# A change to a kernel

A Trainium2 kernel in raw Bass. Each change is traced through the code before it is run; then its result is given, and at the end why.

## The inputs

From the reference program:

~~~python
D_MODEL = 1024
BATCH = 1
SEQ = 512
DEPTH = 2
DEC_BATCH = 8
DEC_SEQ = 1
PAST_LEN = 4096
PAGE_SIZE = 128
GDN_HEADS = D_MODEL // 128
GDN_DK = 128
GDN_DV = 128
GDN_DIM = GDN_HEADS * GDN_DK
CONV_W = 4
GDN_CHUNK = 64
GDN_IN = 4 * GDN_DIM + 2 * GDN_HEADS
MLA_HEADS = D_MODEL // 128
Q_LORA = D_MODEL // 2
KV_LORA = D_MODEL // 4
NOPE_DIM = 128
ROPE_DIM = 64
QK_DIM = NOPE_DIM + ROPE_DIM
V_DIM = 128
MLA_IN = Q_LORA + KV_LORA + ROPE_DIM
ROPE_THETA = 10000.0
ATTN_BLOCK = 128
SOFTMAX_SCALE = QK_DIM ** -0.5
PEER_HEADS = 8
N_KEYS = 128
N_EXPERTS = N_KEYS * N_KEYS
PEER_TOPK = 16
PEER_QDIM = 256
PEER_HALF = PEER_QDIM // 2
PEER_BLOCK = 128
EPS = 1e-6
N_GDN = (DEPTH + 1) // 2
N_MLA = DEPTH // 2
kernel_name = 'hybrid_gdn_mla_peer_step'
~~~

The reference program's inputs, by name, type and shape:

~~~text
x_prompt: float32 [1, 512, 1024]
x_sample: float32 [8, 1, 1024]
cache_latent: float32 [1, 320, 128, 256]
cache_krope: float32 [1, 320, 128, 64]
cache_kscale: float32 [1, 320, 128, 8]
page_table: int32 [8, 32]
state_ssm: float32 [1, 8, 8, 128, 128]
state_conv: float32 [1, 8, 3, 3072]
norm_mix: float32 [2, 1024]
norm_ffn: float32 [2, 1024]
gdn_w_in: float32 [1, 1024, 4112]
gdn_conv_w: float32 [1, 4, 3072]
gdn_a_log: float32 [1, 8]
gdn_dt_bias: float32 [1, 8]
gdn_out_norm: float32 [1, 128]
gdn_w_out: float32 [1, 1024, 1024]
mla_w_in: float32 [1, 1024, 832]
mla_cq_norm: float32 [1, 512]
mla_ckv_norm: float32 [1, 256]
mla_w_uq: float32 [1, 512, 1536]
mla_q_norm: float32 [1, 192]
mla_k_norm: float32 [1, 192]
mla_w_uk: float32 [1, 256, 8, 128]
mla_w_uv: float32 [1, 256, 8, 128]
mla_w_out: float32 [1, 1024, 1024]
peer_w_q: float32 [2, 1024, 2048]
peer_sub_keys: float32 [2, 8, 2, 128, 128]
peer_u: float32 [2, 16384, 1024]
peer_v: float32 [2, 16384, 1024]
~~~

## The kernel

This version passes the check below. Parts that the changes do not touch are left out, as marked.

~~~python
from contextlib import ExitStack
import concourse.bass as bass
from concourse import mybir
ALU = mybir.AluOpType
ACT = mybir.ActivationFunctionType
AX = mybir.AxisListType
F32 = mybir.dt.float32
U32 = mybir.dt.uint32
ds = bass.ds
P = 128
D = 1024
KD = D // P
# ... lines 13 to 15 left out
ROWS = SEQ + NS
H = 8
# ... lines 18 to 21 left out
QL, KL, RD = 512, 256, 64
QK = HD + RD
MIN = QL + KL + RD
PAST = 4096
PAGE = 128
PER = PAST // P
GRP = PAGE // PER
TOPK = 16
NK = 128
# ... lines 31 to 34 left out
C_ID, C_ONE, C_UP, C_STRICT, C_NEG, C_LEVEL = 0, 1, 2, 3, 4, 5
# ... lines 36 to 48 left out
class Core:
    def __init__(self, nc, ctx, ins, outs):
        self.nc, self.ctx, self.i, self.o = nc, ctx, ins, outs
# ... lines 52 to 56 left out
        self.const = self.sbuf(ctx, "const", [P, N_CONST, P])
        self.ident = self.const[:, C_ID, :]
        self.ones = self.const[:, C_ONE, :]
        self.eps = self.sbuf(ctx, "eps", [P, 1])[:, 0:1]
    def sbuf(self, ctx, name, shape, dtype=F32):
        self.n += 1
        return ctx.enter_context(self.nc.sbuf_tensor(f"{name}_{self.n}", shape, dtype))
    def psum(self, ctx, name, shape):
        self.n += 1
        return ctx.enter_context(self.nc.psum_tensor(f"{name}_{self.n}", shape, F32))
class Marks:
    def __init__(self, core, prefix, **per):
        self.core, self.per = core, per
        self.sems = {n: core.nc.alloc_semaphore(f"{prefix}_{n}_{core.phase}") for n in per}
        core.phase += 1
    def __getitem__(self, name):
        return self.sems[name]
    def at(self, name, i, k):
        return self.sems[name], i * self.per[name] + k
    def __enter__(self):
        return self
    def __exit__(self, *error):
        if error[0] is None:
            self.core.nc.clear_and_free_semaphores(list(self.sems.values()))
            self.core.nc.all_engine_barrier()
def rows_of(core, t):
    return (core.x[:, t, :], P) if t < NT else (core.xs[:, :], NS)
def norm(core, gain, xn, xns, xnT):
    nc = core.nc
    T = NT + 1
# ... lines 87 to 143 left out
def part(tile, n, width):
    dims = " ".join("abcd"[:len(tile.shape) - 1])
    flat = tile[:].rearrange(f"p {dims} -> p ({dims})") if len(tile.shape) > 2 else tile
    return flat[:, ds(n * width, width)]
def gdn_in(core, xnT, F, Fs, taps, ba):
    nc = core.nc
    W = 4
    NC, PAD = KINDS * H, CW - 1
    PART = ROWS // 2
    with Marks(core, "gdn", **{f"landed{w}": 16 for w in range(W)}, small=48, made=1, raw=1, sraw=1, kept=1, conved=1, silu=1,
# ... lines 154 to 160 left out
        inp = core.sbuf(ctx, "inp", [P, 2, PAD + ROWS])
# ... lines 162 to 249 left out
def gdn_gate(core, ba, cols, srep, gout):
    nc = core.nc
    N = NT * H
    with Marks(core, "gate", inp=32, step=17, acts=6, summed=2) as s, ExitStack() as ctx:
        inp, step, acts, summed = (s[n] for n in ("inp", "step", "acts", "summed"))
# ... lines 255 to 262 left out
        psum = core.psum(ctx, "sums", [P, 3, 2 * H * NS])
# ... lines 264 to 287 left out
                def then(ins):
                    ins.then_inc(step, 1)
                    n[0] += 1
                    dve.wait_ge(step, n[0])
# ... lines 292 to 354 left out
def gdn_seq(core, F, cols, gout):
# ... lines 356 to 359 left out
    def flat(tile):
        return tile[:, :, :].rearrange("p t c -> p (t c)")
# ... lines 362 to 364 left out
    with Marks(core, "seq", rowed=8, staged=2, summed=2, diff=4, decay=4, masks=4, normed=6, signed=2,
# ... lines 366 to 376 left out
        T, U, X = two("T"), two("U"), two("X")
        S = two("S", (P, NT + 1, P))
# ... lines 379 to 381 left out
        with nc.Block() as block:
# ... lines 383 to 404 left out
            def _(act):
                with act.Fori(0, H // 2) as i:
# ... lines 407 to 424 left out
                    for a in range(2):
                        after(act, at("o_made", i, 2 * (NT - 1) + a + 1))
                        act.activation(X[a][:, :, :], pC[a][:, :, :], ACT.Square).then_inc(s["o_square"], 1)
# ... lines 428 to 431 left out
            def _(pe):
# ... lines 433 to 440 left out
                with pe.Fori(0, H // 2) as i:
                    for a in range(2):
# ... lines 443 to 446 left out
                        pe.matmul(flat(pD[a]), core.ones, flat(rq[a]), start=True, stop=True).then_inc(s["summed"], 1)
                    for a in range(2):
# ... lines 449 to 453 left out
                        turn(pB[a], vT[a]).then_inc(s["turned"], 1)
                    for j in range(LV):
# ... lines 456 to 463 left out
                        for a in range(2):
                            after(pe, at("joined_out", i, 2 * j + a + 1))
                            each(pB[a], X[a], U[a]).then_inc(s["stepped"], 1)
# ... lines 467 to 488 left out
            def _(dve):
                with dve.Fori(0, H // 2) as i:
# ... lines 491 to 496 left out
                    for a in range(2):
                        h = 2 * i + a
                        after(dve, at("summed", i, a + 1), at("o_turned", i, 0))
                        dve.tensor_tensor(flat(kT[a]), part(F, h + H, SEQ), flat(pC[a]), ALU.mult).then_inc(s["normed"], 1)
                        dve.tensor_tensor(flat(qT[a]), part(F, h, SEQ), flat(pD[a]), ALU.mult).then_inc(s["normed"], 1)
# ... lines 502 to 504 left out
                        dve.scalar_tensor_tensor(flat(nA[a]), flat(pB[a]), -1.0, flat(X[a]), ALU.mult, ALU.mult).then_inc(s["signed"], 1)
                    for a in range(2):
# ... lines 507 to 513 left out
                        dve.tensor_tensor(U[a][:, :, :], U[a][:, :, :], mask(C_ID), ALU.add).then_inc(s["seeded"], 1)
# ... lines 515 to 518 left out
                    for j in range(LV):
                        for a in range(2):
                            after(dve, at("stepped", i, 2 * j + a + 1))
                            dve.tensor_tensor(U[a][:, :, :], pB[a][:, :, :], U[a][:, :, :], ALU.add).then_inc(s["grown"], 1)
                    for t in range(NT):
# ... lines 524 to 526 left out
                        for a in range(2):
                            after(dve, at("s_made", i, 2 * t + a + 1), at("stored", i, 0))
                            if t == 0:
                                dve.tensor_copy(S[a][:, 1, :], pD[a][:, 0, :]).then_inc(s["state"], 1)
                            else:
                                after(dve, at("state", i, 2 * (t - 1) + a + 1))
                                dve.scalar_tensor_tensor(S[a][:, t + 1, :], S[a][:, t, :], part(cols, 2 * i + a + (5 * NT * H + t * H), 1),
                                                         pD[a][:, t, :], ALU.mult, ALU.add).then_inc(s["state"], 1)
                    for a in range(2):
                        after(dve, at("o_square", i, a + 1))
                        dve.tensor_reduce(st[a][:, 0, :], X[a][:, :, :], AX.X, ALU.add).then_inc(s["o_stat"], 1)
                        after(dve, at("o_stat", i, 3 * a + 1))
                        dve.tensor_scalar(st[a][:, 1, :], st[a][:, 0, :], 1.0 / HD, EPS, ALU.mult, ALU.add).then_inc(s["o_stat"], 1)
# ... lines 540 to 544 left out
                    for a in range(2):
                        h = 2 * i + a
                        after(dve, at("o_turned", i, a + 1))
                        dve.scalar_tensor_tensor(part(F, h, SEQ), flat(pA[a]), gout[:, 0:1], part(F, h + 3 * H, SEQ), ALU.mult, ALU.mult).then_inc(s["gated"], 1)
            @block.sync
            def _(sp):
                with sp.Fori(0, H // 2) as i:
                    for a in range(2):
                        after(sp, at("state", i, 2 * (NT - 1) + a + 1))
                        sp.dma_start(core.o["ssm_p"][ds(2 * i + a, 1), :, :].rearrange("o k v -> (o k) v"), S[a][:, NT, :]).then_inc(s["stored"], 16)
                sp.wait_ge(s["stored"], 16 * H)
def gdn_dec(core, Fs, srep, gout, os):
    nc = core.nc
    G, N = 4, H * NS
    with Marks(core, "dec", square=3, sums=2, root=2, prep=7, staged=4, landed0=16, landed1=16, u_made=2, tmp=6,
# ... lines 560 to 572 left out
        pS = core.psum(ctx, "pS", [P, 2 * N])
        pU = [core.psum(ctx, "pU", [P, G, P]) for _ in range(2)]
        pO = [core.psum(ctx, "pO", [P, G]) for _ in range(2)]
# ... lines 576 to 578 left out
        with nc.Block() as block:
            @block.sync
            def _(sp):
                def states(i, a):
                    sp.dma_start(S0[a][:, :, :], core.i["state_ssm"][ds((2 * i + a) * G, G), :, :].rearrange("j k v -> k j v")).then_inc(s[f"landed{a}"], 16)
                def turn(i, last):
                    for a in range(2):
# ... lines 586 to 588 left out
                        sp.dma_start(core.o["ssm_s"][ds((2 * i + a) * G, G), :, :].rearrange("j k v -> k j v"), S1[a][:, :, :]).then_inc(s["stored"], 16)
# ... lines 590 to 596 left out
            def _(act):
                act.activation(sq[:, :], f[:, 0:2 * N], ACT.Square).then_inc(s["square"], 1)
                act.wait_ge(s["sums"], 1)
                act.activation(sq[:, :], pS[:, :], ACT.Sqrt, bias=core.eps).then_inc(s["root"], 1)
                act.wait_ge(s["prep"], 5)
                with act.Fori(0, N // G // 2) as i:
                    for a in range(2):
                        apart(act, at("u_made", i, 0))
                        act.activation(nk4[a][:, :], part(nkb, 2 * i + a, G), ACT.Copy).then_inc(s["staged"], 1)
                        act.activation(bv4[a][:, :], part(bv, 2 * i + a, G), ACT.Copy).then_inc(s["staged"], 1)
                    for a in range(2):
                        after(act, at("o_made", i, a + 1))
                        act.activation(part(o, 2 * i + a, G), pO[a][:, :], ACT.Copy).then_inc(s["o_out"], 1)
# ... lines 610 to 614 left out
            def _(pe):
                pe.wait_ge(s["square"], 1)
                pe.matmul(pS[:, :], core.ones, sq[:, :], start=True, stop=True).then_inc(s["sums"], 1)
# ... lines 618 to 631 left out
                pe.matmul(pS[:, 0:N], core.ones, sq[:, 0:N], start=True, stop=True).then_inc(s["sums"], 1)
            @block.vector
            def _(dve):
# ... lines 635 to 642 left out
                with dve.Fori(0, N // G // 2) as i:
                    for a in range(2):
# ... lines 645 to 647 left out
                        dve.tensor_tensor(S1[a][:, :, :], S0[a][:, :, :],
                                          srep[:, 1, :][:, ds(g * G, G)].rearrange("p (j o) -> p j o", o=1).to_broadcast([P, G, P]), ALU.mult).then_inc(s["tmp"], 1)
                        after(dve, at("tmp", i, 3 * a + 2))
                        dve.tensor_tensor(S1[a][:, :, :], S1[a][:, :, :], t1[a][:, :, :], ALU.add).then_inc(s["tmp"], 1)
                dve.wait_ge(s["sums"], 2)
                dve.tensor_scalar(sq[:, 0:N], pS[:, 0:N], 1.0 / HD, EPS, ALU.mult, ALU.add).then_inc(s["post"], 1)
# ... lines 654 to 659 left out
def out_proj(core, rows, weight):
# ... lines 661 to 663 left out
    with Marks(core, "out", landed0=16, landed1=16, made=1, added=1) as s, ExitStack() as ctx:
        w = core.sbuf(ctx, "w", [P, KD, D])
        bank = [core.psum(ctx, "bank", [P, HALF]) for _ in range(B)]
        with nc.Block() as block:
# ... lines 668 to 684 left out
            def _(dve):
                for c in range(2):
                    for t in range(NT + 1):
# ... lines 688 to 691 left out
                        dve.tensor_tensor(x, bank[j % B][:n, :], x, ALU.add).then_inc(s["added"], 1)
# ... lines 693 to 712 left out
        self.pick = sb(ctx, "pick", [n, 2, TOPK])
# ... lines 714 to 716 left out
def top_k(dve, s, name, v, k, scores, counting, index, half):
    n = k.n
    done = [TOP_HALF * half]
    def step(ins):
        ins.then_inc(s[name], 1)
        done[0] += 1
    def then(ins):
        step(ins)
        apart(dve, s.at(name, v, done[0]))
    def best(lots):
        for values, numbers, data, rest in lots:
            last = dve.max(values[:, 0:8], data)
            (then if data is lots[-1][2] else step)(last)
        for values, numbers, data, rest in lots:
            step(dve.max_index(numbers[:, 0:8], values[:, 0:8], data))
        for values, numbers, data, rest in lots:
            last = dve.match_replace(rest, values[:, 0:8], data, -3.0e38)
            (then if data is lots[-1][2] else step)(last)
        for values, numbers, data, rest in lots:
            last = dve.max(values[:, 8:16], rest)
            (then if data is lots[-1][2] else step)(last)
        for values, numbers, data, rest in lots:
# ... lines 739 to 755 left out
        last = dve.tensor_tensor(k.hit[:, p, :, :], wide(k.tabf[:, p, :]),
                                 counting[:n, :].rearrange("p (o b) -> p o b", o=1).to_broadcast([n, TOPK, TOPK]), ALU.is_equal)
        (then if p else step)(last)
    for p in range(2):
        last = dve.tensor_tensor(k.hit[:, p, :, :], k.hit[:, p, :, :], k.sif[:, p:p + 1, :].to_broadcast([n, TOPK, TOPK]), ALU.mult)
# ... lines 761 to 764 left out
def peer(core, xn, xns, xnT, weight, keys, uv):
# ... lines 766 to 769 left out
    with Marks(core, "peer", inp=48, w0=16, w1=16, q_first=2, first_out=2, q_made=2, q_out=4, scored=1, top=TOP_STEPS, exped=1, gate=2, spread=1,
# ... lines 771 to 794 left out
        pS = core.psum(ctx, "pS", [P, 2, NK])
# ... lines 796 to 804 left out
        with nc.Block() as block:
            @block.sync
            def _(sp):
                for p in range(2):
                    sp.dma_start(w[:, p, :, :], weight[p]).then_inc(s[f"w{p}"], 16)
                sp.dma_start(sk[:, :, :], keys).then_inc(s["inp"], 16)
                sp.dma_start(counting[:, :], core.i["counting"]).then_inc(s["inp"], 16)
                sp.dma_start(same[:, :, :], core.i["same"]).then_inc(s["inp"], 16)
                with sp.Fori(1, H) as h:
                    for p in range(2):
                        after(sp, at("q_made", h - 1, p + 1))
                        sp.dma_start(w[:, p, :, :], weight[ds(2 * h + p, 1), :, :, :].rearrange("o p k n -> (o p) k n")).then_inc(s[f"w{p}"], 16)
# ... lines 817 to 834 left out
            def _(act):
                def queries(h, p, start=0):
# ... lines 837 to 839 left out
                    act.activation(q[:, p, start:SEQ], pq[:, start:], ACT.Copy).then_inc(s["q_out"], 1)
                    act.activation(q[:, p, SEQ:], pqs[:, :], ACT.Copy).then_inc(s["q_out"], 1)
# ... lines 842 to 844 left out
                for p in range(2):
                    after(act, (s["q_first"], p + 1))
                    act.activation(q[:, p, 0:P], po[p][:, 0:P], ACT.Copy).then_inc(s["first_out"], 1)
# ... lines 848 to 850 left out
                def head(h, first, last):
                    for t in range(NT):
# ... lines 853 to 855 left out
                        for g in range(GRPS):
# ... lines 857 to 859 left out
                            for c in range(GRP_C * g, GRP_C * g + GRP_C):
                                if c == RING or c == 0:
                                    after(act, at("pv", u, c - RING + GRP_C) if c or t or not first else (s["pv"], 0))
                                act.activation(diag[:, c % RING, :], gated[a][:, c, :], ACT.Copy, scale=hg[a][:, c:c + 1]).then_inc(s["diag"], 1)
# ... lines 864 to 874 left out
            def _(dve):
# ... lines 876 to 887 left out
                dve.wait_ge(s["inp"], 48)
# ... lines 889 to 891 left out
                def add(u, t):
                    after(dve, at("pv", u, TOPK))
                    dve.tensor_tensor(core.x[:, t, :], po[t % 2][:, :], core.x[:, t, :], ALU.add).then_inc(s["added"], 1)
                def head(h, first, last):
                    for t in range(NT):
                        u, a = NT * h + t, t % 2
                        more = not (last and t == NT - 1)
                        for c in range(TOPK):
# ... lines 900 to 920 left out
                            if c == 13 and t == 2:
# ... lines 922 to 924 left out
                                dve.tensor_scalar(part(sgate, h, TOPK), ks.e[:, :], ks.z[:, 1:2], None, ALU.mult).then_inc(s["sgate"], 1)
# ... lines 926 to 938 left out
                dve.tensor_tensor(core.xs[:, :], po[0][:NS, :], core.xs[:, :], ALU.add).then_inc(s["sadded"], 1)
            @block.tensor
            def _(pe):
# ... lines 942 to 959 left out
                pe.wait_ge(s["inp"], 48)
# ... lines 961 to 963 left out
                def head(h, first, last_head):
                    for t in range(NT):
# ... lines 966 to 972 left out
                        if last_head and t == NT - 1:
                            pe.wait_ge(s["sgate"], 2 * H)
                            pe.transpose(pT[:, 0, 0:NS], sidx[:, :], core.const[:NS, C_ID, 0:NS])
                            pe.transpose(pT[:, 1, 0:NS], sgate[:, :], core.const[:NS, C_ID, 0:NS]).then_inc(s["flip"], 1)
# ... lines 977 to 1013 left out
def mla_in(core, xnT, lat, kr, cqT, ckvT, krTs, cos, sin):
    nc = core.nc
    T = NT + 1
    HR = RD // 2
    with Marks(core, "min", w_q=16, w_k=16, gain=64, proj=1, square=2, mean=1, root=1, inv=1, normed=2, rope=4, turned=1, copied=3,
# ... lines 1019 to 1032 left out
        with nc.Block() as block:
            @block.sync
            def _(sp):
# ... lines 1036 to 1039 left out
                sp.dma_start(gk[:, :], core.i["g_ckv"].to_broadcast([P, KL])).then_inc(s["gain"], 16)
# ... lines 1041 to 1049 left out
            def _(pe):
                pe.wait_ge(s["w_q"], 16)
                for t in range(T + 1):
# ... lines 1053 to 1062 left out
                    if t:
# ... lines 1064 to 1073 left out
                        last.then_inc(s["turned"], 1)
            @block.scalar
            def _(act):
                for t in range(T + 1):
                    if t < T:
# ... lines 1079 to 1083 left out
                        act.activation(junk[:n, QL:], pk[t % 2][:n, 0:KL], ACT.Square, accum_out=st[:n, t, 0, 1:2]).then_inc(s["square"], 1)
                        after(act, at("mean", t, 1))
                        act.activation(st[:n, t, 1, :], st[:n, t, 1, :], ACT.Sqrt).then_inc(s["root"], 1)
                    if t:
# ... lines 1088 to 1090 left out
                        act.activation(cqT[:, :, P * u:P * u + n], pt[:, :, :n], ACT.Copy).then_inc(s["copied"], 1)
                        act.activation(ckvT[:, :, P * u:P * u + n], pu[:, 0:2, :n], ACT.Copy).then_inc(s["copied"], 1)
                        act.activation(krTs[:, :], pu[:RD, 2, 0:NS] if u == NT else core.const[:RD, C_ID, 0:NS], ACT.Copy).then_inc(s["copied"], 1)
# ... lines 1094 to 1096 left out
            def _(dve):
                dve.wait_ge(s["gain"], 64)
                for t in range(T):
# ... lines 1100 to 1102 left out
                    dve.tensor_scalar(st[:n, t, 1, 1:2], st[:n, t, 0, 1:2], 1.0 / KL, EPS, ALU.mult, ALU.add).then_inc(s["mean"], 1)
# ... lines 1104 to 1107 left out
                    dve.scalar_tensor_tensor(lat[:n, t, :], pk[t % 2][:n, 0:KL], st[:n, t, 2, 1:2], gk[:n, :], ALU.mult, ALU.mult).then_inc(s["normed"], 1)
# ... lines 1109 to 1115 left out
def mla_qkv(core, lat, kr, cqT, ckvT, cos, sin, q, kn, kr8, v, ksc, wuv):
    nc = core.nc
    T = NT + 1
    QW = H * QK
    with Marks(core, "qkv", w_k=16, w_v=16, w_q=16, gain=32, gains=1, q_made=1, q_out=1, k_made=1, v_made=1, v_out=1, k_square=2, q_square=1, rope=4, stat=11,
# ... lines 1121 to 1135 left out
        with nc.Block() as block:
# ... lines 1137 to 1164 left out
            def _(act):
                for t in range(T):
                    n = P if t < NT else NS
                    if t < NT:
                        after(act, at("v_made", t, 1))
                        act.activation(v[:n, t, :, :], pv[:n, :, :], ACT.Copy).then_inc(s["v_out"], 1)
# ... lines 1171 to 1176 left out
                    act.activation(q[:n, t, :, :], pq[:n, :].rearrange("p (h d) -> p h d", h=H), ACT.Copy).then_inc(s["q_out"], 1)
# ... lines 1178 to 1182 left out
            def _(dve):
                dve.wait_ge(s["gain"], 32)
                dve.tensor_tensor(g[:, 2, :], g[:, 0, :], g[:, 1, :], ALU.mult).then_inc(s["gains"], 1)
                for t in range(T):
# ... lines 1187 to 1190 left out
                    dve.tensor_reduce(st[:n, 0, :], sqk[:n, :, :], AX.X, ALU.add).then_inc(s["stat"], 1)
                    after(dve, at("stat", t, 1))
                    dve.tensor_scalar(st[:n, 1, :], st[:n, 0, :], krs[:n, t:t + 1], 1.0 / QK, ALU.add, ALU.mult).then_inc(s["stat"], 1)
                    after(dve, at("stat", t, 2))
                    dve.tensor_scalar(st[:n, 1, :], st[:n, 1, :], EPS, None, ALU.add).then_inc(s["stat"], 1)
# ... lines 1196 to 1202 left out
                    dve.tensor_scalar(st[:n, 2, :], st[:n, 2, :], -0.5, 1.5, ALU.mult, ALU.add).then_inc(s["stat"], 1)
# ... lines 1204 to 1221 left out
                    dve.tensor_reduce(st[:n, 3, :], sq[:n, :, :], AX.X, ALU.add).then_inc(s["stat"], 1)
                    after(dve, at("stat", t, 9))
                    dve.tensor_scalar(st[:n, 4, :], st[:n, 3, :], 1.0 / QK, EPS, ALU.mult, ALU.add).then_inc(s["stat"], 1)
# ... lines 1225 to 1230 left out
def mla_seq(core, q, kn, kr8, v, oT):
    nc = core.nc
    with Marks(core, "att", q_staged=4, k_staged=6, q_turned=2, k_turned=2, q_copied=4, k_copied=4, scored=2 * NT, low=2 * NT, exped=2 * NT,
# ... lines 1234 to 1237 left out
        qn, qr, knh, krh, vh = (two(n, (P, NT, w)) for n, w in (("qn", P), ("qr", RD), ("knh", P), ("krh", RD), ("vh", P)))
# ... lines 1239 to 1246 left out
        with nc.Block() as block:
# ... lines 1248 to 1255 left out
            def _(act):
                with act.Fori(0, H // 2) as i:
                    for a in range(2):
                        apart(act, at("q_turned", i, 0))
                        act.activation(qn[a][:, :, :], head(q, 2 * i + a, 0, HD), ACT.Copy).then_inc(s["q_staged"], 1)
                        act.activation(qr[a][:, :, :], head(q, 2 * i + a, HD, QK), ACT.Copy).then_inc(s["q_staged"], 1)
                    for a in range(2):
                        after(act, at("q_turned", i, a + 1))
                        act.activation(qnT[a][:, :], bank[a][0][:, :], ACT.Copy).then_inc(s["q_copied"], 1)
                        act.activation(qrT[a][:, :], bank[a][1][:RD, :], ACT.Copy).then_inc(s["q_copied"], 1)
# ... lines 1266 to 1271 left out
                    for t in range(0, NT, 2):
                        for a in range(2):
                            after(act, at("p_turned", i, 2 * t + a + 1))
                            act.activation(pT[a][:, t, 0:P * (t + 1)], bank[a][t][:, 0:P * (t + 1)], ACT.Copy).then_inc(s["p_even"], 1)
                    for a in range(2):
                        apart(act, at("summed", i, a + 1))
                        act.activation(part(oT, 2 * i + a, SEQ), bank[a][0][:, :], ACT.Copy).then_inc(s["out"], 1)
            @block.vector
            def _(dve):
                with dve.Fori(0, H // 2) as i:
# ... lines 1282 to 1285 left out
                    for t in range(NT):
                        for a in range(2):
                            after(dve, at("scored", i, 2 * t + a + 1))
                            dve.tensor_reduce(st[a][:, 0, t:t + 1], bank[a][t][:, 0:P * (t + 1)], AX.X, ALU.max, negate=True).then_inc(s["low"], 1)
# ... lines 1290 to 1301 left out
            def _(pe):
                def turn(out, src, width):
                    for t in range(NT):
                        last = pe.transpose(out[:width, P * t:P * t + P], src[:, t, 0:width], core.ident)
                    return last
                with pe.Fori(0, H // 2) as i:
                    for a in range(2):
                        after(pe, at("q_staged", i, 2 * a + 2), at("out", i, 0))
                        turn(bank[a][0], qn[a], HD)
                        turn(bank[a][1], qr[a], RD).then_inc(s["q_turned"], 1)
# ... lines 1312 to 1314 left out
                    for t in range(NT):
                        n = P * (t + 1)
                        for a in range(2):
# ... lines 1318 to 1323 left out
                            pe.matmul(out[:, rows], core.ident, core.const[:, C_NEG, :], start=False, stop=True).then_inc(s["scored"], 1)
                    for t in range(NT):
                        for a in range(2):
                            after(pe, at("p_done", i, 2 * t + a + 1))
                            for j in range(t + 1):
                                last = pe.transpose(bank[a][t][:, P * j:P * j + P], p[a][:, t, P * j:P * j + P], core.ident)
                            last.then_inc(s["p_turned"], 1)
                    for a in range(2):
                        after(pe, at("p_even", i, NT - 2 + a + 1), at("p_odd", i, NT - 2 + a + 1))
                        for t in range(NT):
                            for j in range(t + 1):
                                last = pe.matmul(bank[a][0][:, P * t:P * t + P], vh[a][:, j, :], pT[a][:, t, P * j:P * j + P], start=j == 0, stop=j == t)
                        last.then_inc(s["summed"], 1)
def mla_dec(core, q, ckvT, krTs, ksc, wuv, os):
# ... lines 1338 to 1347 stand in the diff
        at = s.at
        wukT = core.sbuf(ctx, "wukT", [P, H, KL])
        ptab = core.sbuf(ctx, "ptab", [P, NS], mybir.dt.int32)
        rest = core.sbuf(ctx, "rest", [P, 1])
        ptf = core.sbuf(ctx, "ptf", [P, NS + 2])
        idx = [core.sbuf(ctx, "idx", [P, 1], U32) for _ in range(2)]
        c = [core.sbuf(ctx, "c", [P, PER, KL]) for _ in range(2)]
        kr = [core.sbuf(ctx, "kr", [P, PER, RD]) for _ in range(2)]
        ks = [core.sbuf(ctx, "ks", [P, PER, H]) for _ in range(2)]
# ... lines 1357 to 1365 stand in the diff
        krep = core.sbuf(ctx, "krep", [P, N])
        cT = [core.sbuf(ctx, "cT", [P, 2, BQ, P]) for _ in range(2)]
        rT = [core.sbuf(ctx, "rT", [P, BQ // 2, P]) for _ in range(2)]
# ... lines 1369 to 1381 stand in the diff
        def flat(tile):
            return tile[:, :, :].rearrange("p a b -> p (a b)")
        def before(i, a):
            return (i, 0) if a else (i - 1, 1)
        def turns(eng, turn):
            turn(0, True)
            with eng.Fori(1, TURNS) as i:
                turn(i, False)
        with nc.Block() as block:
            @block.sync
            def _(sp):
                with nc.allow_non_contiguous_dma(reason="a page number for each partition"):
                    for r in range(GRP):
                        sp.dma_start(ptab[r:P:GRP, :], core.i["page_table"].rearrange("b g -> g b")).then_inc(s["inp"], 16)
                sp.dma_start(rest[:, :], core.i["rest"]).then_inc(s["inp"], 16)
                sp.dma_start(wukT[:, :, :], core.i["w_ukT"]).then_inc(s["inp"], 16)
            @block.gpsimd
            def _(pool):
                def gather(a, *lots):
                    for dst, src, name in lots:
                        pool.indirect_dma_start(out=flat(dst[a]), out_offset=None, in_=core.i[src],
# ... lines 1403 to 1413 left out
                        apart(pool, at("pv", i - 1, a + 1))
                        gather(a, latents)
            @block.scalar
            def _(act):
                def soften(i, a):
                    after(act, at(f"soft{a}", i, 7))
                    act.activation(S[a][:, :, :], S[a][:, :, :], ACT.Exp).then_inc(s["exped"], 1)
# ... lines 1421 to 1427 stand in the diff
                            after(act, at("flip", i, NG * a + g + 1))
                            act.activation(cT[g % 2][:, 0, :, :], b0[g % 2][:, :, :], ACT.Copy).then_inc(s["half0"], 1)
                            act.activation(rT[g % 2][:, :, :], b2[:, :, :], ACT.Copy).then_inc(s["keyr"], 1)
                            if a or not first:
                                if g == 3:
                                    soften(*before(i, a))
                                if g == 6:
# ... lines 1435 to 1438 left out
            @block.tensor
            def _(pe):
                pe.wait_ge(s["inp"], 96)
                eye = core.const[:NS, C_ID, 0:NS]
                for h in range(H):
                    pe.transpose(pM[:, NS * h:NS * h + NS], q[:NS, NT, h, 0:HD], eye)
                for h in range(H):
# ... lines 1446 to 1463 stand in the diff
                        pe.transpose(b1[g % 2][:, j, :], c[a][:, BQ * g + j, P:], core.ident)
                    if g or a or not isinstance(i, int):
                        after(pe, at("keyr", i, NG * a + g))
                    for j in range(BQ // 2):
                        last = pe.transpose(b2[:, j, :], kr[a][:, BQ * g + 2 * j:BQ * g + 2 * j + 2, :].rearrange("p j r -> p (j r)"), core.ident)
# ... lines 1469 to 1482 stand in the diff
                        after(pe, (s[f"lc{a}"], i * 16 + 16), (s[f"lr{a}"], i * 16 + 16))
                    if n or not first:
                        after(pe, at("half0", i, n - 1), at("half1", i, n - 1))
                    flips(i, a, g)
                    if n or not first:
                        after(pe, at("half0", i, n), at("half1", i, n), at("keyr", i, n), at("lined", i, n - 1))
                        if g == 1:
                            after(pe, at("staged", i, 2 * a + 2))
# ... lines 1491 to 1497 left out
                            last.then_inc(s["scored"], 1)
                def maximum(i, a):
                    after(pe, at(f"soft{a}", i, 2), at("o", i, 3 * a))
                    pe.transpose(pM[:H, 0:P], m[a][:, 0, :], core.ident).then_inc(s["maxed"], 1)
                def spread_maximum(i, a):
                    after(pe, at(f"soft{a}", i, 4))
                    pe.matmul(pM[:, M_SPREAD], core.ones[:H, :], mx[a][:, 1:1 + H], start=True, stop=True).then_inc(s["spread"], 1)
# ... lines 1505 to 1517 stand in the diff
                        for g in range(NG):
                            step(i, a, g, first)
                            if a or not first:
                                {2: maximum, 3: spread_maximum, 4: values, 7: sums}.get(g, lambda i, a: None)(*before(i, a))
                turns(pe, turn)
                after(pe, at("half0", TURNS, 0), at("half1", TURNS, 0), at("keyr", TURNS, 0), at("lined", TURNS, -1))
                scores(1, NG - 1)
                back(NG - 2)
                after(pe, at("lined", TURNS, 0))
# ... lines 1527 to 1530 left out
                for h in range(H):
                    for e in range(2):
                        last = pe.matmul(pO[:, NS * h:NS * h + NS], wuv[:, e, HD * h:HD * h + HD], olat[:, e, :, h], start=e == 0, stop=e == 1)
                last.then_inc(s["final"], 1)
            @block.vector
            def _(dve):
                done = [0]
                def then(ins):
                    ins.then_inc(s["step"], 1)
                    done[0] += 1
                    dve.wait_ge(s["step"], done[0])
                def number(v, a):
                    dve.tensor_copy(idx[a][:, :], part(ptf, v, 1)).then_inc(s["idx"], 1)
# ... lines 1544 to 1549 stand in the diff
                for a in range(2):
                    number(a, a)
                dve.wait_ge(s["turned"], 1)
                then(dve.tensor_copy(qnT[:, :, :], pM[:, 0:N].rearrange("p (h b) -> p h b", h=H)))
                then(dve.tensor_copy(qr2[:RD, 0:NS, 0, :], pS[:RD, H:2 * H, :].rearrange("p h b -> p b h")))
                then(dve.tensor_copy(qr2[RD:, 0:NS, 1, :], pS[RD:, 0:H, :].rearrange("p h b -> p b h")))
                dve.wait_ge(s["lat_made"], 1)
                for e in range(2):
                    then(dve.tensor_copy(qlat[:, e, 0:NS, :], pO[:, e * N:e * N + N].rearrange("p (h b) -> p b h", h=H)))
                for e in range(2):
                    then(dve.tensor_tensor(prod[:, e, :, :], qlat[:, e, 0:NS, :], ckvT[:, e, T0:T0 + NS].rearrange("p (b o) -> p b o", o=1).to_broadcast([P, NS, H]), ALU.mult))
                then(dve.tensor_tensor(prod[:RD, 2, :, :], qr2[:RD, 0:NS, 0, :], krTs[:, :].rearrange("p (b o) -> p b o", o=1).to_broadcast([RD, NS, H]), ALU.mult))
                then(dve.tensor_tensor(spread[:, :, :], core.const[:NS, C_ID, 0:NS].rearrange("p (b o) -> p b o", o=1).to_broadcast([NS, NS, H]),
                                       ksc[:NS, NT:NT + 1, :].to_broadcast([NS, NS, H]), ALU.mult))
                dve.wait_ge(s["self_made"], 1)
# ... lines 1565 to 1575 stand in the diff
                    return m[a][:, k:k + 1, :].to_broadcast([P, PER, H])
                def largest(i, a):
                    after(dve, at("scored", i, a + 1), (s[f"lk{a}"], i * 16 + 16), at("pv", i, 0))
                    soft(a, dve.scalar_tensor_tensor(flat(S[a]), flat(pS), SCALE, flat(ks[a]), ALU.mult, ALU.mult))
                    after(dve, at(f"soft{a}", i, 1))
                    soft(a, dve.tensor_reduce(m[a][:, 0, :], S[a][:, :, :].rearrange("p j h -> p h j"), AX.X, ALU.max))
                def over_all(i, a):
                    after(dve, at("maxed", i, a + 1))
                    soft(a, dve.tensor_reduce(mx[a][:, 0:1], pM[:H, 0:P], AX.X, ALU.max))
                    after(dve, at(f"soft{a}", i, 3))
                    soft(a, dve.tensor_scalar(mx[a][:, 1:1 + H], core.const[:H, C_ID, 0:H], mx[a][:, 0:1], None, ALU.mult))
                def lowered(i, a):
                    after(dve, at("spread", i, a + 1))
                    soft(a, dve.tensor_tensor(m[a][:, 1, :], pM[:, M_SPREAD], part(sself, 2 * i + a, H), ALU.max))
                    after(dve, at(f"soft{a}", i, 5))
                    soft(a, dve.tensor_tensor(m[a][:, 2, :], part(sself, 2 * i + a, H), m[a][:, 1, :], ALU.subtract))
                    soft(a, dve.tensor_tensor(S[a][:, :, :], S[a][:, :, :], minus(a, 1), ALU.subtract))
                def summed(i, a):
                    after(dve, at("exped", i, 2 * a + 2))
                    soft(a, dve.tensor_reduce(m[a][:, 4, :], S[a][:, :, :].rearrange("p j h -> p h j"), AX.X, ALU.add))
                def divided(i, a):
                    after(dve, at("v_turned", i, a + 1))
                    soft(a, dve.tensor_tensor(m[a][:, 5, :], pM[:, M_SUM], m[a][:, 3, :], ALU.add))
                    after(dve, at(f"soft{a}", i, 9))
                    soft(a, dve.reciprocal(m[a][:, 5, :], m[a][:, 5, :]))
                    for e in range(2):
                        dve.scalar_tensor_tensor(part(olat, e * NS + 2 * i + a, H), m[a][:, 3, :], part(ckvT, e * ROWS + T0 + 2 * i + a, 1),
                                                 pM[:, P + (2 + e) * H:P + (3 + e) * H], ALU.mult, ALU.add).then_inc(s["o"], 1)
                    after(dve, at(f"soft{a}", i, 10), at("o", i, 3 * a + 2))
                    both = olat[:, :, ds(2 * i + a, 1), :].rearrange("p e o h -> p e (o h)")
                    dve.tensor_tensor(both, both, m[a][:, 5:6, :].to_broadcast([P, 2, H]), ALU.mult).then_inc(s["o"], 1)
                def turn(i, first):
                    for a in range(2):
                        for g in range(NG):
                            after(dve, at("flip", i, NG * a + g + 1))
                            dve.tensor_copy(cT[g % 2][:, 1, :, :], b1[g % 2][:, :, :]).then_inc(s["half1"], 1)
# ... lines 1612 to 1626 left out
                dve.tensor_copy(os[:, :], pO[:, 0:N]).then_inc(s["step"], 1)
def load(core):
    nc = core.nc
    with Marks(core, "load", all=48, eps=1) as s, nc.Block() as block:
        @block.sync
        def _(sp):
            sp.dma_start(core.const[:, :, :], core.i["const"]).then_inc(s["all"], 16)
# ... lines 1634 to 1708 left out
        core = Core(nc, ctx, ins, outs)
# ... lines 1710 to 1731 left out
        "const": c(np.stack([np.broadcast_to(t, (P, P)).astype(np.float32) for t in tiles], 1)),
# ... lines 1733 to 1759 left out
def kernel(**inputs):
# ... lines 1761 to 1765 left out
    ins = {n[3:]: nc.dram_tensor(n, a.shape, mybir.dt.from_np(a.dtype), kind="ExternalInput").ap() for n, a in arrays.items()}
# ... lines 1767 to 1776 left out
~~~

## The check

Each version is built for the chip and then run in the instruction-level simulator with its race detector on. The run must end, and the outputs must be finite and agree with the reference within bounds. A version can fail by a data race, a semaphore race, a deadlock, NaN or inf, wrong values, a read of memory that it has not written, or a refusal by the build. The simulator fills memory that was never written with NaN and refuses most reads of bytes that still belong to an earlier tile.

## Change 1, to the kernel above

~~~diff
--- before.py
+++ after.py
@@ -1338,10 +1338,11 @@
     nc = core.nc
     N = NS * H
     BQ = 4
+    COLS = P // BQ
     NG = PER // BQ
     T0 = SEQ
     TURNS = NS // 2
-    with Marks(core, "pag", inp=96, step=15, turned=1, lat_made=1, self_made=1,
+    with Marks(core, "pag", inp=96, step=17, turned=1, lat_made=1, self_made=1,
                idx=2, lc0=16, lc1=16, lr0=16, lr1=16, lk0=16, lk1=16,
                flip=2 * NG, half0=2 * NG, half1=2 * NG, keyr=2 * NG, dotted=2 * NG, lined=2 * NG, staged=4, scored=2, soft0=10, soft1=10, maxed=2, spread=2, exped=4,
                pv=2, v_out=2, v_turned=2, o=6, final=1) as s, ExitStack() as ctx:
@@ -1357,9 +1358,10 @@
         qnT = core.sbuf(ctx, "qnT", [P, H, NS])
         qr2 = core.sbuf(ctx, "qr2", [P, NS + 1, 2, H])
         qlat = core.sbuf(ctx, "qlat", [P, 2, NS + 1, H])
-        ql = [core.sbuf(ctx, "ql", [P, 2, H]) for _ in range(2)]
-        qr = [core.sbuf(ctx, "qr", [P, 2, H]) for _ in range(2)]
-        lines = [core.sbuf(ctx, "lines", [H, BQ, P]) for _ in range(2)]
+        ql = [core.sbuf(ctx, "ql", [P, 2, COLS]) for _ in range(2)]
+        qr = [core.sbuf(ctx, "qr", [P, 2, COLS]) for _ in range(2)]
+        lines = [core.sbuf(ctx, "lines", [P, P]) for _ in range(2)]
+        pick = core.sbuf(ctx, "pick", [P, COLS])
         prod = core.sbuf(ctx, "prod", [P, 3, NS, H])
         spread = core.sbuf(ctx, "spread", [NS, NS, H])
         sself = core.sbuf(ctx, "sself", [P, N])
@@ -1369,13 +1371,13 @@
         S = [core.sbuf(ctx, "S", [P, PER, H]) for _ in range(2)]
         m = [core.sbuf(ctx, "m", [P, 6, H]) for _ in range(2)]
         mx = [core.sbuf(ctx, "mx", [H, 1 + H]) for _ in range(2)]
-        vs = core.sbuf(ctx, "vs", [H, KL])
+        vs = core.sbuf(ctx, "vs", [P, KL])
         olat = core.sbuf(ctx, "olat", [P, 2, NS, H])
         b0 = [core.psum(ctx, "b0", [P, BQ, P]) for _ in range(2)]
         b1 = [core.psum(ctx, "b1", [P, BQ, P]) for _ in range(2)]
         b2 = core.psum(ctx, "b2", [P, BQ // 2, P])
         pS = core.psum(ctx, "pS", [P, PER, H])
-        pL = core.psum(ctx, "pL", [P, BQ, P])
+        pL = core.psum(ctx, "pL", [P, P])
         pMO = core.psum(ctx, "pMO", [P, P + 4 * H + KL])
         pM, pO = pMO[:, 0:P + 4 * H], pMO[:, P + 4 * H:]
         M_SPREAD, M_SUM, M_VALUE = (slice(P + k * H, P + (k + w) * H) for k, w in ((0, 1), (1, 1), (2, 2)))
@@ -1421,7 +1423,7 @@
                     act.activation(m[a][:, 3, :], m[a][:, 2, :], ACT.Exp).then_inc(s["exped"], 1)
                 def value_out(i, a):
                     after(act, at("pv", i, a + 1), at("v_turned", i, a))
-                    act.activation(vs[:, :], pO[:H, :], ACT.Copy).then_inc(s["v_out"], 1)
+                    act.activation(vs[:, :], pO[:, :], ACT.Copy).then_inc(s["v_out"], 1)
                 def turn(i, first):
                     for a in range(2):
                         for g in range(NG):
@@ -1446,18 +1448,19 @@
                     pe.transpose(pS[:, h, :], q[:NS, NT, h, QK - P:QK], eye)
                     last = pe.transpose(pS[:RD, H + h, :], q[:NS, NT, h, HD:QK], eye)
                 last.then_inc(s["turned"], 1)
-                pe.wait_ge(s["step"], 8)
+                pe.wait_ge(s["step"], 13)
                 for h in range(H):
                     for e in range(2):
                         last = pe.matmul(pO[:, e * N + NS * h:e * N + NS * h + NS], wukT[:, h, P * e:P * e + P], qnT[:, h, :], start=True, stop=True)
                 last.then_inc(s["lat_made"], 1)
-                pe.wait_ge(s["step"], 14)
+                pe.wait_ge(s["step"], 19)
                 own = pS[:, 0:NS, :].rearrange("p b h -> p (b h)")
                 pe.matmul(own, core.ones, prod[:, 0, :, :].rearrange("p b h -> p (b h)"), start=True, stop=False)
                 pe.matmul(own, core.ones, prod[:, 1, :, :].rearrange("p b h -> p (b h)"), start=False, stop=False)
                 pe.matmul(own, core.ones[:RD, :], prod[:RD, 2, :, :].rearrange("p b h -> p (b h)"), start=False, stop=True)
                 pe.matmul(pM[:, 0:N], core.ones[:NS, :], spread[:, :, :].rearrange("p b h -> p (b h)"), start=True, stop=True).then_inc(s["self_made"], 1)
-                pe.wait_ge(s["step"], 16)
+                pe.wait_ge(s["step"], 21)
+                pe.matmul(pO[:, :], core.ident, core.const[:, C_ID:C_ID + 2, :].rearrange("p a c -> p (a c)"), start=True, stop=True)
                 def flips(i, a, g):
                     for j in range(BQ):
                         pe.transpose(b0[g % 2][:, j, :], c[a][:, BQ * g + j, 0:P], core.ident)
@@ -1469,14 +1472,14 @@
                     last.then_inc(s["flip"], 1)
                 def scores(a, g):
                     for e in range(2):
-                        pe.matmul(pL[:H, :, :].rearrange("p j c -> p (j c)"), ql[a][:, e, :], cT[g % 2][:, e, :, :].rearrange("p j c -> p (j c)"), start=e == 0, stop=False)
-                    for e in range(2):
-                        last = pe.matmul(pL[:H, e:BQ:2, :], qr[a][:, e, :], rT[g % 2][:, :, :], start=False, stop=e == 1)
+                        for j in range(BQ):
+                            pe.matmul(pL[COLS * j:COLS * j + COLS, :], ql[a][:, e, :], cT[g % 2][:, e, j, :], start=e == 0, stop=False)
+                    for j in range(BQ):
+                        last = pe.matmul(pL[COLS * j:COLS * j + COLS, :], qr[a][:, j % 2, :], rT[g % 2][:, j // 2, :], start=False, stop=True)
                     last.then_inc(s["dotted"], 1)
                 def back(g):
-                    for j in range(BQ):
-                        last = pe.transpose(pS[:, BQ * g + j, :], lines[g % 2][:, j, :], core.const[:H, C_ID, 0:H])
-                    return last
+                    return pe.matmul(pS[:, BQ * g:BQ * g + BQ, :], lines[g % 2][:, :],
+                                     core.ident.rearrange("p (j c) -> p j c", c=COLS)[:, :, 0:H], start=True, stop=True)
                 def step(i, a, g, first):
                     n = NG * a + g
                     if g == 0:
@@ -1505,13 +1508,14 @@
                 def values(i, a):
                     after(pe, at("exped", i, 2 * a + 2), at("v_out", i, a))
                     for j in range(PER):
-                        last = pe.matmul(pO[:H, :], S[a][:, j, :], c[a][:, j, :], start=j == 0, stop=j == PER - 1)
+                        b = COLS * (j % BQ)
+                        last = pe.matmul(pO[b:b + H, :], S[a][:, j, :], c[a][:, j, :], start=j < BQ, stop=j >= PER - BQ)
                     last.then_inc(s["pv"], 1)
                 def sums(i, a):
                     after(pe, at(f"soft{a}", i, 8), at("v_out", i, a + 1))
                     pe.matmul(pM[:, M_SUM], core.ones, m[a][:, 4, :], start=True, stop=True)
                     for e in range(2):
-                        last = pe.transpose(pM[:, P + (2 + e) * H:P + (3 + e) * H], vs[:, P * e:P * e + P], core.const[:H, C_ID, 0:H])
+                        last = pe.matmul(pM[:, P + (2 + e) * H:P + (3 + e) * H], vs[:, P * e:P * e + P], pick[:, 0:H], start=True, stop=True)
                     last.then_inc(s["v_turned"], 1)
                 def turn(i, first):
                     for a in range(2):
@@ -1544,6 +1548,10 @@
                 then(dve.memset(qr2[:, :, :, :], 0.0))
                 then(dve.memset(qlat[:, :, :, :], 0.0))
                 then(dve.memset(ptf[:, :], 0.0))
+                for a in range(2):
+                    then(dve.memset(ql[a][:, :, :], 0.0))
+                    then(dve.memset(qr[a][:, :, :], 0.0))
+                then(dve.tensor_reduce(pick[:, :], core.ident.rearrange("p (j c) -> p c j", c=COLS), AX.X, ALU.add))
                 dve.wait_ge(s["inp"], 96)
                 then(dve.tensor_copy(ptf[:, 0:NS], ptab[:, :]))
                 then(dve.scalar_tensor_tensor(ptf[:, 0:NS], ptf[:, 0:NS], float(GRP), rest[:, 0:1].to_broadcast([P, NS]), ALU.mult, ALU.add))
@@ -1565,11 +1573,11 @@
                 then(dve.tensor_copy(krep[:, :], pM[:, 0:N]))
                 then(dve.scalar_tensor_tensor(sself[:, :], pS[:, 0:NS, :].rearrange("p b h -> p (b h)"), SCALE, krep[:, :], ALU.mult, ALU.mult))
                 def stage(v, a):
-                    dve.tensor_copy(ql[a][:, :, :], qlat[:, :, ds(v, 1), :].rearrange("p e o h -> p e (o h)")).then_inc(s["staged"], 1)
-                    dve.tensor_copy(flat(qr[a]), part(qr2, v, 2 * H)).then_inc(s["staged"], 1)
+                    dve.tensor_copy(ql[a][:, :, 0:H], qlat[:, :, ds(v, 1), :].rearrange("p e o h -> p e (o h)")).then_inc(s["staged"], 1)
+                    dve.tensor_copy(qr[a][:, :, 0:H], qr2[:, ds(v, 1), :, :].rearrange("p o e h -> p (o e) h")).then_inc(s["staged"], 1)
                 def line(i, n):
                     after(dve, at("dotted", i, n))
-                    dve.tensor_copy(lines[(n - 1) % 2][:, :, :], pL[:H, :, :]).then_inc(s["lined"], 1)
+                    dve.tensor_copy(lines[(n - 1) % 2][:, :], pL[:, :]).then_inc(s["lined"], 1)
                 def soft(a, ins):
                     ins.then_inc(s[f"soft{a}"], 1)
                 def minus(a, k):
~~~

### Trace

**Step 1. Hunks in order.**
- Constants: `COLS = P // BQ` = 32. The `step` entry in Marks goes 15 to 17.
- SBUF: `ql`, `qr` become [128, 2, 32]; `lines` [128, 128]; new `pick` [128, 32]; `vs` [128, 256].
- PSUM: `pL` becomes [128, 128].
- ScalarE: `value_out` reads all 128 rows of `pO`.
- TensorE: `step` waits 8/14/16 become 13/19/21, and a matmul over all of `pO` is added.
- `scores` writes four 32-row blocks of `pL`; `back` becomes one matmul into `pS`.
- `values` writes `pO` at rows 0, 32, 64 and 96; `sums` contracts `vs` with `pick`.
- VectorE: four memsets and one reduce through `then`; `stage` writes columns 0:8; `line` copies all of `pL`.

**Step 2. Semaphore `step`.** Old count: three memsets and two `ptf` operations make 5. `qnT` and two `qr2` copies make 8, two `qlat` copies 10, `prod` 12 and 13, `spread` 14, `krep` 15, `sself` 16. The new block adds 2×2+1 = 5, so the same points are 13, 19 and 21, which are the three new waits. Is 17 too small for `step` in Marks? That number is used only through `at`, and `then` and the TensorE waits use raw totals. The old 15 was also below its total of 16. No printed line breaks.

**Step 3. Space.** Per partition, `ql` and `qr` add 2·48·4 = 384 bytes each, `pick` adds 128, `vs` adds nothing, and `lines` gives back 2·1536 bytes. The total shrinks. In PSUM, does the smaller `pL` (512 B) let `pMO` (416·4 = 1664 B) straddle a bank? Packed byte by byte, the old `b2` (1 KiB) and `pS` (1 KiB) would have shared one bank. `largest` reads `pS` on VectorE while TensorE transposes into `b2` with no wait between them, which would be a collision in the version that passes. That points to one bank per tensor: 2+2+1+1+1+1 = 8, before and after. The allocator's code is not printed.

**Step 4. `scores`.** For e=0, j=0..3, `ql[a][:, e, :]` is [128,32] stationary and `cT[g % 2][:, e, j, :]` is [128,128] moving; the output is `pL[32j:32j+32, :]`. Do four open groups in one bank clear each other? Trainium skill, "PSUM — Partial Sum Buffer": `first_mm` clears the bank only in the quadrants written, and groups in different quadrants are independent. Each block is exactly one quadrant, so j=1's start leaves j=0's bits. e=1 and the `qr` matmul then add. Output starts 0/32/64/96 are the legal column positions by "TensorE: Matmul & The Clock Gate".

For the rope part, `b2[:, j, :]` transposes a pair of keys, so rows 0:64 of `rT` are the even key and 64:128 the odd. `qr[a][:, j % 2, :]` with `rT[:, j // 2, :]` takes j=3 from slot 1 and pair 1. `qr2[RD:, ..., 1, :]` fills that half and the memset zeroes the other. Correct.

**Step 5. Columns 8:32 of `ql` and `qr`.** `stage` writes only `0:H`. The memsets write 0 over the whole tiles, and `then` waits for each before going on. Before any staged copy VectorE has waited on them, so there is no overlap. Rows 32j+8..31 of `pL` come out as 0, and nothing is unwritten when `line` copies `pL[:, :]`. The `qr` source `qr2[:, ds(v, 1), :, :]` has shape [128,1,2,8]; o has count 1 and stride 16 over e's stride 8, so `(o e)` merges to [128,2,8]. Its slot index is the one used for `qlat`, which also has NS+1 slots.

**Step 6. `back`.** lhsT is `lines[g % 2]` (K = 32j+h, M = token). The right side is [128,4,8] with a 1 at row 32j+h for column (j,h). The output `pS[:, 4g:4g+4, :]` gets `lines[32j+h, token]`, for g=0, 3 and 7 alike. Shapes agree, 32 columns. Multiplying zeros with the other rows is safe since all are finite. The start flag clears bits, not data, so earlier g blocks stay. The instruction is returned for callers, as before. Waits on `dotted` and `lined` keep their counts, one increment on the last matmul. The same page says matmuls complete in program order, so that one covers the group.

**Step 7. `values`.** j=0 goes to rows 0:8, j=1 to 32:40, j=2 to 64:72, j=3 to 96:104, each with start; j=4 adds at row 0; j=28..31 stop. Four quadrants with eight terms each. No other matmul is issued between these, since the loop is straight. Each start clears its own quadrant, also over `pM` columns in the same bank, but data remain readable.

**Step 8. Rows 8:32 of each quadrant in `pO`.** `value_out` reads them; who wrote them? The added `pe.matmul(pO[:, :], core.ident, const[:, 0:2, :])` puts the identity and ones over 128×256 elements, 256 columns inside one bank. It sits before the loop on TensorE, after `step` 21, so VectorE's reads of `pO` (`qlat`) and of `pM` (`krep`) are over. Later 8-row matmuls set bits in the quadrant but leave the data of unnamed rows. Rows 8:32 therefore stay finite.

**Step 9. `pick` and `sums`.** The reduce views the identity as [128, 32, 4] and sums j, so `pick[p, c]` is 1 where p % 32 == c. In columns 0:8, rows with p % 32 ≥ 8 are zero, which removes the primed values. The result is the sum over j of `vs[32j+h, v]` at [v, h], the old transpose's layout. `pick` is written by step 10, before TensorE passes 21. `vs` is guarded by `v_out`, and its rewrite by `at("v_turned", i, a)`.

**Step 10. Bank collisions in `pMO`.** `values` and `value_out` now also use quadrants 1–3. Could an access there meet them that formerly missed quadrant 0? The other accesses are `pM[:H]` (quadrant 0), and `pM[:, ...]` and `pO[:, ...]` (all quadrants). Each already touched quadrant 0, so the order needed is the old one: `soft` before `exped` before `values`, then `pv`, `v_out`, `sums`, `v_turned`. The priming matmul precedes any `maxed` or `spread`, so no reader is active. `pL` writes still follow `lined`. Some waits in `step` and the tail are left out.

**Step 11. Weighing.** No certain fault was found. The riskiest access is the full read `pO[:, :]`, closed by the priming matmul after `pe.wait_ge(s["step"], 21)` and by the zeros of `pick`. Remaining doubts are the builder's acceptance of outputs starting at partition 96 and the unseen waits. The forecast is a pass.

Verdict before the run: it passes the check (chance of passing: 84 in 100).

### Result

The version passed the check. It also gave the right result on a Trainium2 chip.

## Why change 1 passed

A near version read memory that it had not written, or went out of bounds:

~~~text
RuntimeError: Attempt to read data for psum tensor pMO_317 (id: 65) accessed memory that's potentially conflicting with
  - bank_271 (line 66, 
~~~

From that version to this one:

~~~diff
--- before.py
+++ after.py
@@ -1461,4 +1461,5 @@
                 pe.matmul(pM[:, 0:N], core.ones[:NS, :], spread[:, :, :].rearrange("p b h -> p (b h)"), start=True, stop=True).then_inc(s["self_made"], 1)
                 pe.wait_ge(s["step"], 21)
+                pe.matmul(pO[:, :], core.ident, core.const[:, C_ID:C_ID + 2, :].rearrange("p a c -> p (a c)"), start=True, stop=True)
                 def flips(i, a, g):
                     for j in range(BQ):
~~~

`values` writes only eight rows of each 32-row quadrant of `pO` (`pO[b:b + H, :]`, starts 0, 32, 64, 96). `value_out` reads all 128 rows with `act.activation(vs[:, :], pO[:, :], ACT.Copy)`. With DEC_BATCH 8, the `qlat` matmuls earlier wrote all rows but only columns 0:128 of `pO`. Without the added line, rows 8:32 of each quadrant in columns 128:256 were never written under this tensor.

The two versions differ only in the matmul `pe.matmul(pO[:, :], core.ident, core.const[:, C_ID:C_ID + 2, :]...)`. The near version's message names `pMO_317` and memory that conflicts with `bank_271`. `mla_dec` makes 46 tensors up to `pMO`, so its first is number 272 and `bank_271` is the tensor made just before it. That is likely a PSUM tensor of the phase before, such as one of `mla_seq`'s `bank`, whose allocation is not printed. The message does not print the reading instruction; likely it is the first `value_out`. The claim rule comes from the message.

The priming matmul covers 128 rows × 256 columns in one bank. That later starts keep its data in unnamed rows is the skill page's rule: `first_mm` clears bits, not data. In `sums`, `pick[:, 0:H]` gives those finite rows weight zero. In the previous kernel, `pO[:H, :]` was both written and read, so no gap existed. On a chip, stale NaN there would survive a zero weight; not run.

The trace in hindsight. Step 8 decided it: it asked who wrote rows 8:32 and found the priming matmul. It did not mention that columns 0:128 already held the `qlat` results, so the gap was columns 128:256; its conclusion stands.

Step 9's "`pick` is written by step 10" is true but loose. Three memsets, four memsets and one reduce make 8, so `pick` is complete at 8; the two `ptf` operations bring 10. Either is below the wait of 21.

Step 2 gives the old total of `step` as 16, which leaves out the closing `dve.tensor_copy(os[:, :], pO[:, 0:N]).then_inc(s["step"], 1)`. With it the printed increments make 17 before the change and 22 after. No wait value depends on it.

Step 3 inferred one bank per tensor without the allocator's code, and steps 2 and 10 left part of the waits unseen. The result settles the build's fit, the outputs that start at partition 96, and that the unseen waits suffice in these runs.

To carry over. When a change widens a PSUM read to all partitions while the matmuls still write a few rows per quadrant, find the write that covers every row and every column in between, and check that the consumer gives those rows zero weight.
